# A change to a kernel

A Trainium2 kernel in raw Bass. Each change is traced through the code before it is run; then its result is given, and at the end why.

## The inputs

From the reference program:

~~~python
D_MODEL = 1024
BATCH = 1
SEQ = 512
DEPTH = 2
N_GROUPS = 4
GROUP_WIDTH = D_MODEL // N_GROUPS
D_MIX = N_GROUPS * GROUP_WIDTH
HEAD_DIM = 64
N_HEADS_G = GROUP_WIDTH // HEAD_DIM
RWKV_LORA = 32
RWKV_DECAY_SCALE = math.exp(-0.5)
RWKV_LNX_EPS = 64e-5
RWKV_IN = 3 * GROUP_WIDTH + 2 * RWKV_LORA
RWKV_COLS = RWKV_IN + GROUP_WIDTH
BRANCH_COLS = 4 * GROUP_WIDTH
W_IN_COLS = RWKV_COLS + 3 * BRANCH_COLS
CONV_WIDTH = 3
MOBA_BLOCK = 256
MOBA_TOPK = 3
MOBA_QBLOCK = 128
RET_CHUNK = 128
REL_BUCKETS = 32
REL_MAX_DIST = 128
NORM_EPS = 1e-6
kernel_name = "hymba_style_rwkv7_conv_moba_retnet_hybrid"
_drawn_inputs = setup_inputs
def setup_inputs(seed: int = 0) -> dict:
    key = jax.random.key(seed)
    ks = jax.random.split(key, 17)
    f32 = jnp.float32
    nrm = lambda k, shape: jax.random.normal(k, shape, f32)
    G, L = GROUP_WIDTH, RWKV_LORA
    return {
        "x": nrm(ks[0], (BATCH, SEQ, D_MODEL)),
        "norm_w": 1.0 + 0.02 * nrm(ks[1], (DEPTH, D_MODEL)),
        "w_in": nrm(ks[2], (DEPTH, D_MODEL, W_IN_COLS)) * D_MODEL ** -0.5,
        "w_out": nrm(ks[3], (DEPTH, D_MIX, D_MODEL)) * D_MIX ** -0.5,
        "rwkv_mu": jax.random.uniform(ks[4], (DEPTH, RWKV_IN), f32),
        "rwkv_w0": 0.5 * nrm(ks[5], (DEPTH, G)),
        "rwkv_w2": nrm(ks[6], (DEPTH, L, G)) * 0.5 * L ** -0.5,
        "rwkv_a0": 0.5 * nrm(ks[7], (DEPTH, G)),
        "rwkv_a2": nrm(ks[8], (DEPTH, L, G)) * 0.5 * L ** -0.5,
        "rwkv_k_k": 0.85 + 0.05 * nrm(ks[9], (DEPTH, G)),
        "rwkv_k_a": 1.0 + 0.05 * nrm(ks[10], (DEPTH, G)),
        "rwkv_r_k": 0.1 * nrm(ks[11], (DEPTH, N_HEADS_G, HEAD_DIM)),
        "rwkv_lnx_w": 1.0 + 0.02 * nrm(ks[12], (DEPTH, G)),
        "rwkv_lnx_b": 0.02 * nrm(ks[13], (DEPTH, G)),
        "conv_w": nrm(ks[14], (DEPTH, CONV_WIDTH, G)) * CONV_WIDTH ** -0.5,
        "rel_bias": 0.5 * nrm(ks[15], (REL_BUCKETS, N_HEADS_G)),
        "final_norm_w": 1.0 + 0.02 * nrm(ks[16], (D_MODEL,)),
    }
def setup_inputs(seed=0):
    import zlib
    import numpy as np
    out = dict(_drawn_inputs(seed))
    spreads = {}
    factors = {'rwkv_k_k': 8.0,
     'rwkv_lnx_w': 6.953,
     'rwkv_lnx_b': 6.882,
     'final_norm_w': 8.165,
     'rel_bias': 3.522}
    for name, (base, spread) in spreads.items():
        noise = np.random.default_rng([zlib.crc32(name.encode()), seed]).standard_normal(out[name].shape)
        drawn = base * np.exp(spread * noise) if base else spread * noise
        out[name] = __import__('jax').numpy.asarray(drawn.astype(out[name].dtype))
    for name, factor in factors.items():
        out[name] = (out[name] * factor).astype(out[name].dtype)
    return out
~~~

## The kernel

This version passes the check below. Parts that the changes do not touch are left out, as marked.

~~~python
import math
from contextlib import ExitStack
import numpy as np
import concourse.bass as bass
from concourse import mybir
F32 = mybir.dt.float32
F32R = mybir.dt.float32r
I32 = mybir.dt.int32
U8 = mybir.dt.uint8
ALU = mybir.AluOpType
ACT = mybir.ActivationFunctionType
AX_X = mybir.AxisListType.X
P = 128
DEPTH = 2
T = 512
D = 1024
G = 256
HEADS = 4
N = 64
NT = T // P
KT = D // P
CH = 64
NCH = T // CH
MATS = NT * HEADS
# ... lines 25 to 31 left out
LEVELS = [16, 32]
RAW, HI, LO = 3, 3, 3
DIST = T + P
RWKV, CONV, MOBA, RET = 0, 1088, 2112, 3136
TILE_COLS = {"wa": 768, "rwkv_g0": 832, "rwkv_g1": 960}
for _base, _names in ((RWKV, ("r", "k", "v")), (CONV, ("cb", "cc", "ch", "conv_g")),
                      (MOBA, ("mq", "mk", "mv", "moba_g")), (RET, ("rq", "rk", "rv", "ret_g"))):
    for _i, _n in enumerate(_names):
        for _p in range(2):
            TILE_COLS[f"{_n}{_p}"] = _base + G * _i + P * _p
TILES = ["k0", "k1", "wa", "r0", "r1", "v0", "v1", "rwkv_g0", "rwkv_g1",
# ... lines 43 to 48 stand in the diff
N_ROWS, N_PAR = 27, 35
MU_ROW = {"r0": 0, "r1": 1, "k0": 2, "k1": 3, "v0": 4, "v1": 5, "wa": 6}
MUC, HW0, HA0, KA2, KA1 = 0, 7, 9, 11, 13
N_DER = 15
CONSTS = [("ident", 128), ("eps", 2), ("one", 1), ("head_mean", 128), ("all_mean", 1), ("rot", 128), ("causal", 128),
          ("score_mask", 320), ("eye64", 64), ("k_decay", 16),
          ("chunk_reset", 512), ("cos", 512), ("sin", 512)]
COL, _at = {}, 0
for _n, _w in CONSTS:
# ... lines 58 to 64 stand in the diff
          ("kk_norm",), ("lora_tanh",), ("shift", "r1"), ("lora",), ("shift", "v0"), ("decay_scan",), ("shift", "v1"),
          ("decay_exp",), ("gate", "rwkv", 0), ("factors",), ("gate", "rwkv", 1)]
    s += [("copy", "rq0"), ("copy", "rq1"), ("bonus",), ("rotate", "rq0"), ("to_rows", "v"), ("copy", "rk0"), ("rotate", "rq1"),
          ("to_rows", "kap"), ("copy", "rk1"), ("rotate", "rk0"), ("to_rows", "bet"), ("copy", "rv0"), ("rotate", "rk1"),
          ("to_rows", "alp"), ("copy", "rv1"), ("scores", 0), ("scores", 1), ("to_rows", "rv"), ("gate", "ret", 0),
          ("scores", 2), ("scores", 3), ("gate", "ret", 1)]
    halves = []
    for kind, job in [("copy", j) for j in ("mq0", "mq1", "mk0", "mk1", "mv0", "mv1")] + [(("gate", "moba", 0), 0), (("gate", "moba", 1), 0)] \
            + [(("conv_c", 0), 0), (("conv_c", 1), 0), (("conv_h", 0), 0), (("conv_h", 1), 0), (("conv_b", 0), 0), (("conv_b", 1), 0),
               (("gate", "conv", 0), 0), (("gate", "conv", 1), 0)]:
# ... lines 75 to 102 stand in the diff
    s += [("split_y", k) for k in Y_ORDER[2:6]] + [("conv_out",)] + [("split_y", k) for k in Y_ORDER[6:]] + [("project_out", m) for m in range(KT)]
    return s
def project_name(step):
    kind = step[0]
    if kind == "gate":
        return f"{step[1]}_g{step[2]}"
    if kind in ("conv_c", "conv_h", "conv_b"):
        return {"conv_c": "cc", "conv_h": "ch", "conv_b": "cb"}[kind] + str(step[1])
    return step[1]
Y_ORDER = [6, 7, 4, 5, 0, 1, 2, 3]
STEPS = layer_steps()
def bank_jobs():
    pro = [("norm_cols", 7, 1)] + [(f"x_in{m}", m, 1) for m in range(KT)] + [("params0", 3, 1), ("params1", 4, 1)]
    layer = []
# ... lines 117 to 125 left out
    for step in STEPS:
        kind = step[0]
# ... lines 128 to 152 left out
        elif kind == "scores":
            for p in range(2):
                for hh in range(2):
                    any6(f"scores{step[1]}{p}{hh}")
# ... lines 157 to 166 stand in the diff
            g = step[1]
            if g == 2 or g == 10:
                layer.append((f"moba_y{g // 10}", 4, 1))
# ... lines 170 to 173 left out
        elif kind == "chunk_b":
            layer += [("b0", 5, 1), ("b1", 6, 1)]
        elif kind == "chunk_uw":
            layer += [(f"uw{t}", (7, 5, 6, 7)[t], 1) for t in range(NT)]
# ... lines 178 to 188 stand in the diff
            layer += [("y20", 5, 1), ("y21", 6, 1)]
        elif kind == "retain":
            i = step[1]
# ... lines 192 to 207 left out
def trunk_kernel(nc, x, norm_w, w_in, w_out, rwkv_mu, rwkv_w0, rwkv_w2, rwkv_a0, rwkv_a2, rwkv_k_k,
# ... lines 209 to 231 left out
    with ExitStack() as ctx:
# ... lines 233 to 236 left out
        act_hi = sb("act_hi", [P, KT, T], F32R)
        act_lo = sb("act_lo", [P, KT, T], F32R)
# ... lines 239 to 241 left out
        PG = 1040
# ... lines 243 to 246 left out
        par = sb("params", [P, DEPTH, N_PAR])
# ... lines 248 to 261 left out
        R, K, V, TH, TA, KN, PI = (pair(i) for i in (0, 1, 2, 3, 4, 5, 7))
# ... lines 263 to 268 left out
        rows = {n: page(i).rearrange("p (t c) -> p t c", t=NT)
                for n, i in (("bet", 13), ("kap", 14), ("v", 15), ("mv", 2), ("rv", 23))}
        SC = pages[:, 16 * PG:16 * PG + MATS * 320].rearrange("p (m c) -> p m c", m=MATS)
        MQ, MK = pair(4), pair(7)
        Ti, TiT, Xm = (page(i).rearrange("p (m c) -> p m c", m=MATS) for i in (3, 5, 6))
# ... lines 274 to 286 left out
        GT, HP, ST = (page(i).rearrange("p (a c i) -> p a c i", a=2, c=NCH) for i in (5, 3, 6))
        RSB, PB, PT = pair(1), pair(1), pair(10)
        Y1 = pair(24)
        CU = pages[:, 23 * PG:24 * PG].rearrange("p (a t) -> p a t", a=2)
        CA = pair(12)
        LNS, RY, RSQ = pair(11), pair(8), pair(24)
        sem = {}
        def s(name):
            if name not in sem:
                sem[name] = ctx.enter_context(nc.semaphore(name))
            return sem[name]
# ... lines 298 to 307 left out
        def at(name, layer, n=None):
            return s(name), layer * SIGNALS[name] + (SIGNALS[name] if n is None else n)
        def full(job, layer):
            b, nf, _, _ = locate(job, layer)
            return bank_full[b], nf + 1
        def read(job, layer, n=None):
            b, _, nr, readers = locate(job, layer)
            return bank_read[b], nr + (readers if n is None else n)
        def ps(job, layer):
            return bank[locate(job, layer)[0]]
        def done(job, layer):
            return bank_read[locate(job, layer)[0]]
# ... lines 320 to 324 left out
        def _(sp):
# ... lines 326 to 436 left out
        def _(pool):
# ... lines 438 to 448 left out
            for i in range(DEPTH * n_stream):
# ... lines 450 to 452 left out
                if i >= HI:
                    before = divmod(i - HI, n_stream)
# ... lines 455 to 459 left out
                if i >= LO:
                    before = divmod(i - LO, n_stream)
# ... lines 462 to 468 left out
        def _(pe):
            mm = pe.matmul
            def begin(job, layer):
                b, nf, nr, _ = locate(job, layer)
                if nr > 0:
                    pe.wait_ge(bank_read[b], nr)
                return bank[b]
            def end(ins, job, layer):
                ins.then_inc(bank_full[locate(job, layer)[0]], 1)
# ... lines 478 to 504 left out
            for layer in range(DEPTH):
                begun = set()
                def product(job, n):
                    i = layer * len(STREAM) + STREAM.index(job)
                    if n == 0:
# ... lines 510 to 523 stand in the diff
                    begun.add(job)
                    for n in range(KT // 2):
                        product(job, n)
                def second_half(job):
# ... lines 528 to 554 left out
                def gate(group, p):
# ... lines 556 to 580 left out
                def to_rows(what):
                    src = {"v": V, "kap": PI, "bet": TA, "alp": AR[:, 0], "mv": MVRAW, "rv": MVRAW}[what]
                    for p in range(2):
                        if what in ("mv", "rv"):
                            pe.wait_ge(*read(f"{what}{p}", layer))
                        elif what == "v":
                            pe.wait_ge(*read(f"v{p}", layer))
                        else:
                            pe.wait_ge(*at({"kap": "kappa", "bet": "beta", "alp": "alpha"}[what], layer))
# ... lines 590 to 593 left out
                def scores(t):
                    if t == 0:
                        pe.wait_ge(*at("rho", layer))
                    for p in range(2):
                        for hh in range(2):
# ... lines 599 to 607 left out
                            end(ins, job, layer)
                def inverse_x(n):
                    for g in range(2):
                        if n == LEVELS[0]:
# ... lines 612 to 641 stand in the diff
                    end(mm(b[:, :], const("rot"), RRAW[:, int(job[-1]), :], start=True, stop=True), f"rot_{job}", layer)
                def attend(g):
                    if 2 <= g:
# ... lines 645 to 655 left out
                    if 1 <= g <= 16:
                        pe.wait_ge(*at("prob_norm", layer, g))
# ... lines 658 to 680 left out
                def chunk_uw():
                    for q in range(2):
                        pe.wait_ge(*read(f"rows_alp{q}", layer))
                        pe.wait_ge(*read(f"b{q}", layer))
                        pe.wait_ge(*read(f"yt{LEVELS[-1]}_{q}", layer))
                    for t in range(NT):
# ... lines 687 to 691 left out
                        end(ins, f"uw{t}", layer)
                def chunk_g():
                    for t in range(NT):
                        pe.wait_ge(*read(f"uw{t}", layer))
# ... lines 696 to 732 stand in the diff
                            pe.wait_ge(*read(j, layer))
                        pe.wait_ge(*at("first_state", layer))
                    else:
                        pe.wait_ge(*read(f"chain{c - 1}", layer))
# ... lines 737 to 742 left out
                def chunk_y():
                    pe.wait_ge(*read(f"chain{NCH - 2}", layer))
# ... lines 745 to 753 left out
                def retain(i):
                    if i == 0:
                        pe.wait_ge(*at("rotated", layer))
# ... lines 757 to 770 left out
                def ln_mean():
# ... lines 772 to 775 left out
                def ln_var():
                    for p in range(2):
                        pe.wait_ge(*at("ln_sq", layer, p + 1))
                        b = begin(f"var{p}", layer)
                        end(mm(b[:, :], head_mean, LNS[:, p, :], start=True, stop=True), f"var{p}", layer)
                def ret_stat():
                    for p in range(2):
                        pe.wait_ge(*at("ret_sq", layer, p + 1))
                        b = begin(f"ret_ms{p}", layer)
                        end(mm(b[:, :], head_mean, RSQ[:, p, :], start=True, stop=True), f"ret_ms{p}", layer)
                def project_out(m):
                    project(f"out{m}")
                    for n in (m - 1, m) if m == KT - 1 else (m - 1,) if m > 0 else ():
                        if layer == DEPTH - 1:
                            row(n)
# ... lines 791 to 797 stand in the diff
                for name, *args in STEPS:
                    if name in run:
                        run[name](*args)
        @block.scalar
        def _(act):
            go = act.activation
# ... lines 804 to 808 left out
            for t in range(NT):
                act.wait_ge(s(f"x_loaded{t}"), 16)
                go(page(12), page(17 + t), ACT.Square, scale=D ** -0.5, accum_out=mean_sq[:, t:t + 1]).then_inc(s("x_mean"), 1)
                act.wait_ge(s("x_mean"), t + 1)
            go(root, mean_sq, ACT.Sqrt, bias=const("eps")[:, 0:1]).then_inc(s("root"), 1)
            for m in range(1, KT, 2):
                act.wait_ge(*full(f"x_in{m}", -1))
                go(XY[:, m, :], ps(f"x_in{m}", -1)[:, :], ACT.Copy).then_inc(done(f"x_in{m}", -1), 1)
            def square_x(layer, m):
# ... lines 818 to 820 left out
                go(half(24, m % 2), XY[:, m, :], ACT.Square).then_inc(s("x_sq"), 1)
            for layer in range(DEPTH + 1):
                if layer > 0:
                    act.wait_ge(*full("stat", layer - 1))
                    go(root, ps("stat", layer - 1)[:, 0:NT], ACT.Sqrt, bias=const("eps")[:, 0:1]).then_inc(done("stat", layer - 1), 1)
# ... lines 826 to 870 left out
                def gate(group, p):
# ... lines 872 to 891 left out
                def to_rows(what):
# ... lines 893 to 907 left out
                def inverse_x(n):
                    for g in range(2):
                        act.wait_ge(*full(f"x{n}_{g}", layer))
                        if n > LEVELS[0]:
                            act.wait_ge(*full(f"yt{n // 2}_{g}", layer))
                        go(Xm[:, 8 * g:8 * g + 8, :], ps(f"x{n}_{g}", layer)[:, :].rearrange("p (m c) -> p m c", m=8), ACT.Copy)\
                            .then_inc(done(f"x{n}_{g}", layer), 1)
                def attend(g):
                    if 1 <= g <= 16:
                        w = ((g - 1) % NT + 1) * P
                        act.wait_ge(*full(f"pt{g - 1}", layer))
                        go(PT[:, g % 2, 0:w], ps(f"pt{g - 1}", layer)[:, 0:w], ACT.Copy).then_inc(done(f"pt{g - 1}", layer), 1)
                    if g <= 15:
                        pb = PB[:, g % 2, 0:(g % NT + 1) * P]
                        act.wait_ge(*at("logit_max", layer, g + 1))
                        go(pb, pb, ACT.Exp, bias=small[:, g % 2:g % 2 + 1], accum_out=small[:, 2 + g % 2:3 + g % 2]).then_inc(s("prob"), 1)
                def conv_c(p):
# ... lines 925 to 927 left out
                    go(CU[:, p, 2:T + 2], ps(f"cc{p}", layer)[:, :], ACT.Copy).then_inc(done(f"cc{p}", layer), 1)
# ... lines 929 to 933 left out
                def chunk_uw():
                    for t in range(NT):
                        act.wait_ge(*full(f"uw{t}", layer))
# ... lines 937 to 950 stand in the diff
                    for u in (2 * i, 2 * i + 1) if i < 8 else ():
                        w = T - u % NT * P
                        if w > P:
# ... lines 954 to 956 left out
                def retain_out(p):
                    act.wait_ge(*full(f"ret_y{p}", layer))
                    go(RSQ[:, p, :], ps(f"ret_y{p}", layer)[:, :], ACT.Square).then_inc(s("ret_sq"), 1)
                    go(RY[:, p, :], ps(f"ret_y{p}", layer)[:, :], ACT.Copy).then_inc(done(f"ret_y{p}", layer), 1)
                def ln_square():
                    for p in range(2):
                        act.wait_ge(*read(f"mean{p}", layer))
                        go(LNS[:, p, :], Y1[:, p, :], ACT.Square).then_inc(s("ln_sq"), 1)
                def ln_var():
                    for p in range(2):
                        act.wait_ge(*full(f"var{p}", layer))
                        go(LNS[:, p, :], ps(f"var{p}", layer)[:, :], ACT.Sqrt, bias=const("eps")[:, 1:2]).then_inc(done(f"var{p}", layer), 1)
                def ret_root():
                    for p in range(2):
# ... lines 971 to 978 stand in the diff
                        act.wait_ge(*at({0: "y_rwkv", 1: "y_conv", 3: "y_ret"}[k // 2], layer, k % 2 + 1))
                    go(act_hi[:, k, :], XY[:, k, :], ACT.Copy).then_inc(s("y_hi"), 1)
                def project_out(m):
# ... lines 982 to 984 left out
                run = dict(norm=norm, shift=shift, kk_square=kk_square, kk_norm=kk_norm, lora_tanh=lora_tanh, lora=lora,
                           decay_exp=decay_exp, gate=gate, copy=copy, to_rows=to_rows,
                           inverse_x=inverse_x, attend=attend, conv_c=conv_c, chunk_b=chunk_b,
                           chunk_uw=chunk_uw, chunk_y1=chunk_y1, retain=retain, retain_out=retain_out,
                           ln_square=ln_square, ln_var=ln_var, ret_root=ret_root, split_y=split_y, project_out=project_out)
# ... lines 990 to 993 left out
        def _(dve):
            tt, ts, stt = dve.tensor_tensor, dve.tensor_scalar, dve.scalar_tensor_tensor
            n_step = [0]
            def mark(ins):
                n_step[0] += 1
                ins.then_inc(s("dve_step"), 1)
                return n_step[0]
            def link(ins):
                dve.wait_ge(s("dve_step"), mark(ins))
# ... lines 1003 to 1019 left out
            for layer in range(DEPTH + 1):
# ... lines 1021 to 1104 left out
                def bonus():
                    for p in range(2):
                        dve.wait_ge(*full(f"bonus{p}", layer))
                        stt(R[:, p, :], ps(f"bonus{p}", layer)[:, :], 64.0, V[:, p, :], ALU.mult, ALU.mult).then_inc(done(f"bonus{p}", layer), 1)
                def gate(group, p):
# ... lines 1110 to 1112 left out
                    stt(XY[:, k, :], XY[:, k, :], 1.0, ps(job, layer)[:, :], ALU.add, ALU.mult).then_inc(done(job, layer), 1)
                def scores(t):
                    for p in range(2):
                        for hh in range(2):
                            job = f"scores{t}{p}{hh}"
                            dve.wait_ge(*full(job, layer))
                            tt(SC[:, t * HEADS + 2 * p + hh, :], ps(job, layer)[:, 0:320], const("score_mask"), ALU.mult).then_inc(done(job, layer), 1)
                def mask(level, transposed, n):
                    return lmask[:, transposed, LEVELS.index(level), :].unsqueeze(1).to_broadcast([P, n, CH])
                def block_rows(part):
# ... lines 1123 to 1127 left out
                    for i in range(*((1, 8), (8, 12), (12, BLK))[part]):
                        prod = AT_prod[:, 0:i, 0:i]
                        link(tt(prod, T_blk[:, 0:i, 0:i].rearrange("p j k -> p k j"), A_blk[:, i:i + 1, 0:i].to_broadcast([P, i, i]), ALU.mult))
                        link(dve.tensor_reduce(T_blk[:, i, 0:i], prod, AX_X, ALU.add))
                    if part == 2:
                        dve.tensor_copy(TT_blk, T_blk.rearrange("p i j -> p j i")).then_inc(s("blocks_done"), 1)
# ... lines 1134 to 1143 stand in the diff
                def rotate(job):
                    p = int(job[-1])
                    j = ["rq0", "rq1", "rk0", "rk1"].index(job)
# ... lines 1147 to 1153 left out
                    tt(raw, ps(f"rot_{job}", layer)[:, :], const("sin"), ALU.mult).then_inc(done(f"rot_{job}", layer), 1)
                    dve.wait_ge(*read(f"rot_{job}", layer))
                    tt(dst, dst, raw, ALU.add).then_inc(s("rotated"), 1)
                def attend(g):
                    if g > 15:
                        return
                    h, _, _, qb = unit(g)
# ... lines 1161 to 1165 left out
                    stt(pb, ps(f"s{g}", layer)[:, 0:w], 0.125, bias[:, h, T - w:T], ALU.mult, ALU.add).then_inc(done(f"s{g}", layer), 1)
                    dve.wait_ge(*read(f"s{g}", layer))
                    dve.tensor_reduce(small[:, g % 2:g % 2 + 1], pb, AX_X, ALU.max, negate=True).then_inc(s("logit_max"), 1)
                    dve.wait_ge(*at("prob", layer, g + 1))
# ... lines 1170 to 1175 left out
                def finish_tile(k, y):
                    return stt(XY[:, k, :], y, 0.5, XY[:, k, :], ALU.mult, ALU.mult)
# ... lines 1178 to 1181 left out
                def conv_h(p):
                    dve.wait_ge(*full(f"ch{p}", layer))
                    dve.wait_ge(*read(f"cc{p}", layer))
                    tt(CU[:, p, 2:T + 2], CU[:, p, 2:T + 2], ps(f"ch{p}", layer)[:, :], ALU.mult).then_inc(done(f"ch{p}", layer), 1)
                    dve.wait_ge(*read(f"ch{p}", layer))
                    dve.wait_ge(*at("conv_pad", layer))
# ... lines 1188 to 1191 left out
                def conv_b(p):
                    dve.wait_ge(*full(f"cb{p}", layer))
                    tt(CA[:, p, :], CA[:, p, :], ps(f"cb{p}", layer)[:, :], ALU.mult).then_inc(done(f"cb{p}", layer), 1)
                def conv_out():
                    for p in range(2):
                        dve.wait_ge(*read(f"conv_g{p}", layer))
                        dve.wait_ge(*read(f"cb{p}", layer))
                        finish_tile(2 + p, CA[:, p, :]).then_inc(s("y_conv"), 1)
                par8 = lambda v, c: v.rearrange("p a (t x) i -> p a t x i", x=2)[:, :, :, c, :]
                chunk_ps = lambda j: ps(j, layer)[:, :].rearrange("p (a t i) -> p a t i", a=2, i=N)
                def chunk_g():
                    for c in range(2):
                        dve.wait_ge(*full(f"g{c}", layer))
# ... lines 1205 to 1220 stand in the diff
                        dve.wait_ge(*full(f"q{c}", layer))
                        for p in range(2):
                            ins = tt(rho[:, p, :, c, :], rho[:, p, :, c, :], chunk_ps(f"q{c}")[:, p], ALU.add)
                        ins.then_inc(done(f"q{c}", layer), 1)
                def chain(c):
                    dve.wait_ge(*full(f"chain{c}", layer))
# ... lines 1227 to 1229 left out
                    ins.then_inc(done(f"chain{c}", layer), 1)
                def chunk_y():
                    for c in range(2):
                        dve.wait_ge(*read(f"y1{c}", layer))
                    for p in range(2):
                        dve.wait_ge(*full(f"y2{p}", layer))
                        tt(Y1[:, p, CH:T], Y1[:, p, CH:T], ps(f"y2{p}", layer)[:, CH:T], ALU.add).then_inc(done(f"y2{p}", layer), 1)
# ... lines 1237 to 1241 left out
                def ln_mean():
                    for p in range(2):
                        dve.wait_ge(*full(f"mean{p}", layer))
                        tt(Y1[:, p, :], Y1[:, p, :], ps(f"mean{p}", layer)[:, :], ALU.subtract).then_inc(done(f"mean{p}", layer), 1)
                def ret_stat():
                    dve.wait_ge(s("ret_eps"), 16 * (layer + 1))
# ... lines 1248 to 1256 stand in the diff
                    dve.wait_ge(s("dve_step"), n_step[0])
# ... lines 1258 to 1276 stand in the diff
                def project_out(m):
                    dve.wait_ge(*full(f"out{m}", layer))
                    dve.wait_ge(s(f"x_back{m}"), 16 * (layer + 1))
                    tt(XY[:, m, :], XY[:, m, :], ps(f"out{m}", layer)[:, :], ALU.add).then_inc(done(f"out{m}", layer), 1)
                    if layer == DEPTH - 1:
# ... lines 1282 to 1288 stand in the diff
                           ln_recip=ln_recip, ln_scale=ln_scale, rwkv_finish=rwkv_finish, split_y=split_y,
                           project_out=project_out, decay_exp=pads)
                for name, *args in STEPS:
# ... lines 1292 to 1333 left out
def kernel(**inputs):
# ... lines 1335 to 1339 left out
    def give(name, a):
        a = _np.ascontiguousarray(a)
        arrays[f"in_{name}_dram"] = a
        args.append(nc.dram_tensor(f"in_{name}_dram", a.shape, mybir.dt.from_np(a.dtype), kind="ExternalInput").ap())
# ... lines 1344 to 1347 left out
    args.append(nc.dram_tensor("x_scratch", (KT, P, T), F32, kind="Internal").ap())
    args.append(nc.dram_tensor("bias_scratch", (HEADS, P, DIST + 1), F32, kind="Internal").ap())
    for n in ("a_scratch", "t_scratch", "tt_scratch"):
        args.append(nc.dram_tensor(n, (MATS, P, CH), F32, kind="Internal").ap())
    args.append(nc.dram_tensor("out_0_dram", (1, T, D), F32, kind="ExternalOutput").ap())
# ... lines 1353 to 1355 left out
~~~

## The check

Each version is built for the chip and then run in the instruction-level simulator with its race detector on. The run must end, and the outputs must be finite and agree with the reference within bounds. A version can fail by a data race, a semaphore race, a deadlock, NaN or inf, wrong values, a read of memory that it has not written, or a refusal by the build. The simulator fills memory that was never written with NaN and refuses most reads of bytes that still belong to an earlier tile. The race detector takes semaphore waits and drains, with what follows from them, as order. Queue order serves between TensorE's matmuls and transposes, except in the row-tile case below; on another engine it does not order a compute instruction's write after an earlier compute instruction's read, whatever the distance. It also counts as data races, when nothing orders them, two engines on one PSUM bank and 32-partition quadrant, reads included; two matmuls from different row tiles of one tiling mode into one bank and quadrant; and two Pool instructions in which different Q7 cores both read or both write the same 16 partitions, the cores being counted from each operand's start partition. A wait on an engine's compute instruction covers its earlier compute instructions. Most reads of SBUF or PSUM bytes last written under another tensor's name are refused, padding included.

## Change 1, to the kernel above

~~~diff
--- before.py
+++ after.py
@@ -43,6 +43,7 @@
          "rq0", "rq1", "rk0", "rk1", "rv0", "rv1", "ret_g0", "ret_g1",
          "mq0", "mq1", "mk0", "mk1", "mv0", "mv1", "moba_g0", "moba_g1",
          "cc0", "cc1", "ch0", "ch1", "cb0", "cb1", "conv_g0", "conv_g1"]
+LAST_TILE = TILES[-1]
 OUT_TILES = [f"out{m}" for m in range(KT)]
 STREAM = TILES + OUT_TILES
 MU, W0, A0, KKP, KAP, RKP, LNW, LNB, CONVW, NORMW = 0, 7, 9, 11, 13, 15, 17, 19, 21, 27
@@ -58,7 +59,6 @@
     COL[_n] = (_at, _at + _w)
     _at += _w
 N_CONST = _at
-INV0 = 5
 def layer_steps():
     s = [("norm",), ("k_pair",)]
     s += [("shift", "k0"), ("shift", "k1"), ("shift", "wa"), ("kk_square",), ("shift", "r0"),
@@ -75,28 +75,29 @@
         step = (kind, job) if kind == "copy" else kind
         halves += [("first_half", project_name(step)), step]
     between = [[] for _ in halves]
-    inverse = [(kind, n) for n in LEVELS for kind in ("inverse_x", "inverse_y")]
-    for i in range(3):
-        between[i].append(("block_rows", i))
-    for i, step in enumerate(inverse):
-        between[INV0 + i].append(step)
     for i in range(9):
         between[i].append(("retain", i))
-    between[4].append(("retain_out", 0))
-    between[8].append(("retain_out", 1))
-    between[9].append(("ret_stat",))
+    for i in range(3):
+        between[1 + i].append(("block_rows", i))
     between[3] += [("chunk_b",)]
-    between[10] += [("ret_root",), ("ret_recip", 0)]
-    between[11] += [("chunk_uw",), ("to_rows", "mv"), ("ret_recip", 1)]
-    after = {1: [("chunk_g",)], 2: [("chunk_h",)], 3: [("chunk_q",), ("chain", 1)], 4: [("chunk_y1",), ("chain", 2)], 5: [("chain", 3)],
-             6: [("chain", 4)], 7: [("chain", 5)], 8: [("chain", 6)], 9: [("chunk_y",)], 10: [("ln_mean",)], 11: [("ln_square",)],
-             12: [("ln_var",)], 13: [("ln_recip", 0)], 14: [("ln_recip", 1)], 15: [("ln_scale",)], 16: [("rwkv_finish",)], 17: []}
+    between[4] += [("retain_out", 0)]
+    for i, step in enumerate([("inverse_x", 16), ("inverse_y", 16), ("inverse_yt", 16), ("inverse_x", 32), ("inverse_yt", 32)]):
+        between[5 + i].insert(0, step)
+    between[8] += [("retain_out", 1)]
+    between[9] += [("ret_stat",)]
+    between[10] += [("chunk_uw",), ("to_rows", "mv"), ("ret_root",)]
+    before = {1: [("chunk_g",)], 2: [("chunk_h", 0)], 3: [("chunk_h", 1)], 4: [("chunk_q",), ("chain", 1)],
+              5: [("chunk_y1", 0), ("chain", 2)], 6: [("chunk_y1", 1), ("chain", 3)], 7: [("chain", 4)], 8: [("chain", 5)],
+              9: [("chain", 6)], 10: [("chunk_y",)], 11: [("ln_mean",)], 12: [("ln_var",)]}
+    after = {0: [("ret_recip", 0)], 1: [("ret_recip", 1)], 2: [("ret_recip", 2)], 3: [("ret_recip", 3), ("ret_finish",)],
+             11: [("ln_square",)], 12: [("ln_recip", 0)], 13: [("ln_recip", 1), ("ln_recip", 2)],
+             14: [("ln_recip", 3), ("ln_scale", 0)], 15: [("ln_scale", 1), ("rwkv_finish", 0)], 16: [("rwkv_finish", 1)]}
     for g in range(18):
-        between[11 + g] += after.get(g, [])
+        between[11 + g] += before.get(g, [])
         between[11 + g] += [("attend", g)]
         if g in (9, 17):
             between[11 + g].append(("attend_out", g // 10))
-    between[13].append(("ret_finish",))
+        between[11 + g] += after.get(g, [])
     for h, extra in zip(halves, between):
         s += [h] + extra
     s = s[:-1] + [("second_half", "conv_g1")] + [("split_y", k) for k in Y_ORDER[:2]] + [s[-1]]
@@ -157,10 +158,9 @@
         elif kind == "inverse_x":
             layer += [(f"x{step[1]}_0", 5, 1), (f"x{step[1]}_1", 6, 1)]
         elif kind == "inverse_y":
-            for g in range(2):
-                if step[1] != LEVELS[-1]:
-                    layer.append((f"y{step[1]}_{g}", 5 + g, 1))
-                layer.append((f"yt{step[1]}_{g}", 7, 1))
+            layer += [(f"y{step[1]}_0", 5, 1), (f"y{step[1]}_1", 6, 1)]
+        elif kind == "inverse_yt":
+            layer += [(f"yt{step[1]}_0", 7, 1), (f"yt{step[1]}_1", 5, 1)]
         elif kind == "rotate":
             any6(f"rot_{step[1]}")
         elif kind == "attend":
@@ -178,11 +178,11 @@
         elif kind == "chunk_g":
             layer += [("g0", 5, 1), ("g1", 6, 1)]
         elif kind == "chunk_h":
-            layer += [("h0", 7, 1), ("h1", 5, 1)]
+            layer.append((f"h{step[1]}", 7 - 2 * step[1], 1))
         elif kind == "chunk_q":
             layer += [("q0", 6, 1), ("q1", 7, 1)]
         elif kind == "chunk_y1":
-            layer += [("y10", 5, 1), ("y11", 6, 1)]
+            layer.append((f"y1{step[1]}", 5 + step[1], 1))
         elif kind == "chain":
             layer.append((f"chain{step[1]}", 7, 1))
         elif kind == "chunk_y":
@@ -510,14 +510,16 @@
                         pe.wait_ge(s("w_split"), i + 1)
                         begin(job, layer)
                     is_out = job in OUT_TILES
-                    k = Y_ORDER[n] if is_out else n
+                    k = Y_ORDER[n] if is_out or job == LAST_TILE else n
                     if job in ("k0", "out0"):
                         pe.wait_ge(*at("y_split" if is_out else "h_split", layer, n + 1))
                     b = ps(job, layer)
                     hi, lo = w_hi[:, i % HI, k, :], w_lo[:, i % LO, k, :]
                     mm(b[:, :], hi, act_hi[:, k, :], start=n == 0, stop=False)
-                    mm(b[:, :], hi, act_lo[:, k, :], start=False, stop=False)
-                    ins = mm(b[:, :], lo, act_hi[:, k, :], start=False, stop=n == KT - 1)
+                    mm(b[:, :], lo, act_hi[:, k, :], start=False, stop=False)
+                    ins = mm(b[:, :], hi, act_lo[:, k, :], start=False, stop=n == KT - 1)
+                    if job == LAST_TILE and n < KT - 1:
+                        ins.then_inc(s("h_used"), 1)
                     if n == KT - 1:
                         end(ins, job, layer)
                 def first_half(job):
@@ -612,30 +614,24 @@
                             pe.wait_ge(s("t_back"), 32 * (layer + 1))
                         else:
                             pe.wait_ge(*read(f"y{n // 2}_{g}", layer))
-                        b = begin(f"x{n}_{g}", layer)
-                        for i in range(8):
-                            for c in range(2):
-                                r = slice(64 * c, 64 * c + 64)
-                                ins = mm(b[r, i * CH:(i + 1) * CH], SC[r, 8 * g + i, 128:192], Ti[r, 8 * g + i, :], start=True, stop=True)
-                        end(ins, f"x{n}_{g}", layer)
+                        each_matrix(f"x{n}_{g}", SC[:, :, 128:192], Ti, g)
                 def inverse_y(n):
+                    for g in range(2):
+                        pe.wait_ge(*read(f"x{n}_{g}", layer))
+                        each_matrix(f"y{n}_{g}", TiT, Xm, g)
+                def inverse_yt(n):
                     for g in range(2):
                         pe.wait_ge(*read(f"x{n}_{g}", layer))
                         if n > LEVELS[0]:
                             pe.wait_ge(*read(f"yt{n // 2}_{g}", layer))
-                        if n != LEVELS[-1]:
-                            b = begin(f"y{n}_{g}", layer)
-                            for i in range(8):
-                                for c in range(2):
-                                    r = slice(64 * c, 64 * c + 64)
-                                    ins = mm(b[r, i * CH:(i + 1) * CH], TiT[r, 8 * g + i, :], Xm[r, 8 * g + i, :], start=True, stop=True)
-                            end(ins, f"y{n}_{g}", layer)
-                        b = begin(f"yt{n}_{g}", layer)
-                        for i in range(8):
-                            for c in range(2):
-                                r = slice(64 * c, 64 * c + 64)
-                                ins = mm(b[r, i * CH:(i + 1) * CH], Xm[r, 8 * g + i, :], TiT[r, 8 * g + i, :], start=True, stop=True)
-                        end(ins, f"yt{n}_{g}", layer)
+                        each_matrix(f"yt{n}_{g}", Xm, TiT, g)
+                def each_matrix(job, lhs, rhs, g):
+                    b = begin(job, layer)
+                    for i in range(8):
+                        for c in range(2):
+                            r = slice(64 * c, 64 * c + 64)
+                            ins = mm(b[r, i * CH:(i + 1) * CH], lhs[r, 8 * g + i, :], rhs[r, 8 * g + i, :], start=True, stop=True)
+                    end(ins, job, layer)
                 def rotate(job):
                     pe.wait_ge(*read(job, layer))
                     b = begin(f"rot_{job}", layer)
@@ -696,37 +692,38 @@
                     for q in range(2):
                         pe.wait_ge(*read(f"rows_bet{q}", layer))
                         pe.wait_ge(*read(f"rows_kap{q}", layer))
-                    by_chunk("g")
-                def chunk_h():
-                    by_chunk("h")
+                    by_chunk("g", 0)
+                    by_chunk("g", 1)
+                def chunk_h(c):
+                    by_chunk("h", c)
                 def chunk_q():
-                    by_chunk("q")
-                def chunk_y1():
-                    by_chunk("y")
-                def by_chunk(what):
+                    by_chunk("q", 0)
+                    by_chunk("q", 1)
+                def chunk_y1(c):
+                    by_chunk("y", c)
+                def by_chunk(what, c):
                     U, W = UW[:, :, 0, :], UW[:, :, 1, :]
-                    for c in range(2):
-                        job = f"{what}{c}" if what != "y" else f"y1{c}"
-                        b = begin(job, layer)
-                        r = slice(64 * c, 64 * c + 64)
-                        for p in range(2):
-                            for t in range(NT):
-                                for hh in range(2):
-                                    h = 2 * p + hh
-                                    m = t * HEADS + h
-                                    o = b[64 * hh:64 * hh + 64, (p * NT + t) * CH:(p * NT + t + 1) * CH]
-                                    bet, kap, v = (rows[x][r, t, h * N:(h + 1) * N] for x in ("bet", "kap", "v"))
-                                    if what == "g":
-                                        ins = mm(o, W[r, m, :], bet, start=True, stop=True)
-                                    elif what == "q":
-                                        ins = mm(o, W[r, m, :], SC[r, m, 192:256], start=True, stop=True)
-                                    elif what == "h":
-                                        mm(o, kap, v, start=True, stop=False)
-                                        ins = mm(o, bet, U[r, m, :], start=False, stop=True)
-                                    else:
-                                        mm(o, v, SC[r, m, 64:128], start=True, stop=False)
-                                        ins = mm(o, U[r, m, :], SC[r, m, 192:256], start=False, stop=True)
-                        end(ins, job, layer)
+                    job = f"{what}{c}" if what != "y" else f"y1{c}"
+                    b = begin(job, layer)
+                    r = slice(64 * c, 64 * c + 64)
+                    for p in range(2):
+                        for t in range(NT):
+                            for hh in range(2):
+                                h = 2 * p + hh
+                                m = t * HEADS + h
+                                o = b[64 * hh:64 * hh + 64, (p * NT + t) * CH:(p * NT + t + 1) * CH]
+                                bet, kap, v = (rows[x][r, t, h * N:(h + 1) * N] for x in ("bet", "kap", "v"))
+                                if what == "g":
+                                    ins = mm(o, W[r, m, :], bet, start=True, stop=True)
+                                elif what == "q":
+                                    ins = mm(o, W[r, m, :], SC[r, m, 192:256], start=True, stop=True)
+                                elif what == "h":
+                                    mm(o, kap, v, start=True, stop=False)
+                                    ins = mm(o, bet, U[r, m, :], start=False, stop=True)
+                                else:
+                                    mm(o, v, SC[r, m, 64:128], start=True, stop=False)
+                                    ins = mm(o, U[r, m, :], SC[r, m, 192:256], start=False, stop=True)
+                    end(ins, job, layer)
                 def chain(c):
                     if c == 1:
                         for j in ("g0", "g1"):
@@ -791,7 +788,7 @@
                         stat(layer, n)
                 run = dict(norm=norm, k_pair=k_pair, first_half=first_half, second_half=second_half, shift=shift, copy=copy, gate=gate, conv_c=conv_c, conv_h=conv_h,
                            conv_b=conv_b, kk_square=kk_square, lora=lora, bonus=bonus, to_rows=to_rows, scores=scores,
-                           inverse_x=inverse_x, inverse_y=inverse_y, rotate=rotate, attend=attend,
+                           inverse_x=inverse_x, inverse_y=inverse_y, inverse_yt=inverse_yt, rotate=rotate, attend=attend,
                            chunk_b=chunk_b, chunk_uw=chunk_uw, chunk_g=chunk_g, chunk_h=chunk_h, chunk_q=chunk_q, chunk_y1=chunk_y1,
                            chain=chain, chunk_y=chunk_y, retain=retain,
                            ln_mean=ln_mean, ln_var=ln_var, ret_stat=ret_stat, project_out=project_out)
@@ -937,14 +934,14 @@
                         go(UW[:, t * HEADS:(t + 1) * HEADS, :, :],
                            ps(f"uw{t}", layer)[:, :].rearrange("p (m x i) -> p m x i", m=HEADS, x=2), ACT.Copy)\
                             .then_inc(done(f"uw{t}", layer), 1)
-                def chunk_y1():
-                    act.wait_ge(*at("y_ret", layer))
-                    for c in range(2):
-                        act.wait_ge(*full(f"y1{c}", layer))
-                        for p in range(2):
-                            ins = go(Y1[:, p, :].rearrange("p (t c i) -> p t c i", c=2, i=CH)[:, :, c, :],
-                                     ps(f"y1{c}", layer)[:, p * 256:(p + 1) * 256].rearrange("p (t i) -> p t i", i=CH), ACT.Copy)
-                        ins.then_inc(done(f"y1{c}", layer), 1)
+                def chunk_y1(c):
+                    if c == 0:
+                        act.wait_ge(*at("y_ret", layer))
+                    act.wait_ge(*full(f"y1{c}", layer))
+                    for p in range(2):
+                        ins = go(Y1[:, p, :].rearrange("p (t c i) -> p t c i", c=2, i=CH)[:, :, c, :],
+                                 ps(f"y1{c}", layer)[:, p * 256:(p + 1) * 256].rearrange("p (t i) -> p t i", i=CH), ACT.Copy)
+                    ins.then_inc(done(f"y1{c}", layer), 1)
                 def retain(i):
                     if layer == 0 and i == 0:
                         act.wait_ge(s("const_b"), 16 * 4)
@@ -971,8 +968,11 @@
                         act.wait_ge(*read(f"ret_ms{p}", layer))
                         go(RSQ[:, p, :], RSQ[:, p, :], ACT.Sqrt).then_inc(s("ret_root"), 1)
                 def split_y(k):
-                    if k == Y_ORDER[0]:
-                        act.wait_ge(*full("conv_g1", layer))
+                    n = Y_ORDER.index(k)
+                    if n < KT - 1:
+                        act.wait_ge(s("h_used"), layer * (KT - 1) + n + 1)
+                    else:
+                        act.wait_ge(*full(LAST_TILE, layer))
                     if k // 2 == 2:
                         act.wait_ge(*read(f"moba_y{k % 2}", layer))
                     else:
@@ -1134,10 +1134,12 @@
                 def inverse_y(n):
                     for g in range(2):
                         m8 = slice(8 * g, 8 * g + 8)
-                        if n != LEVELS[-1]:
-                            dve.wait_ge(*full(f"y{n}_{g}", layer))
-                            dve.copy_predicated(Ti[:, m8, :], mask(n, 0, 8), ps(f"y{n}_{g}", layer)[:, :].rearrange("p (m c) -> p m c", m=8))\
-                                .then_inc(done(f"y{n}_{g}", layer), 1)
+                        dve.wait_ge(*full(f"y{n}_{g}", layer))
+                        dve.copy_predicated(Ti[:, m8, :], mask(n, 0, 8), ps(f"y{n}_{g}", layer)[:, :].rearrange("p (m c) -> p m c", m=8))\
+                            .then_inc(done(f"y{n}_{g}", layer), 1)
+                def inverse_yt(n):
+                    for g in range(2):
+                        m8 = slice(8 * g, 8 * g + 8)
                         dve.wait_ge(*full(f"yt{n}_{g}", layer))
                         dve.copy_predicated(TiT[:, m8, :], mask(n, 1, 8), ps(f"yt{n}_{g}", layer)[:, :].rearrange("p (m c) -> p m c", m=8))\
                             .then_inc(done(f"yt{n}_{g}", layer), 1)
@@ -1205,16 +1207,16 @@
                         for p in range(2):
                             ins = tt(par8(GT, c)[:, p], chunk_ps(f"g{c}")[:, p], const("eye64").unsqueeze(1).to_broadcast([P, NT, N]), ALU.add)
                         ins.then_inc(done(f"g{c}", layer), 1)
-                def chunk_h():
+                def chunk_h(c):
                     we = w_end[:].rearrange("p a (t x) -> p a t x", x=2)
-                    for c in range(2):
-                        dve.wait_ge(*full(f"h{c}", layer))
-                        for p in range(2):
-                            ins = tt(par8(HP, c)[:, p], chunk_ps(f"h{c}")[:, p], we[:, p, :, c].unsqueeze(2).to_broadcast([P, NT, N]), ALU.mult)
-                        ins.then_inc(done(f"h{c}", layer), 1)
-                    for c in range(2):
-                        dve.wait_ge(*read(f"h{c}", layer))
-                    dve.tensor_copy(ST[:, :, 1, :], HP[:, :, 0, :]).then_inc(s("first_state"), 1)
+                    dve.wait_ge(*full(f"h{c}", layer))
+                    for p in range(2):
+                        ins = tt(par8(HP, c)[:, p], chunk_ps(f"h{c}")[:, p], we[:, p, :, c].unsqueeze(2).to_broadcast([P, NT, N]), ALU.mult)
+                    ins.then_inc(done(f"h{c}", layer), 1)
+                    if c == 1:
+                        for j in range(2):
+                            dve.wait_ge(*read(f"h{j}", layer))
+                        dve.tensor_copy(ST[:, :, 1, :], HP[:, :, 0, :]).then_inc(s("first_state"), 1)
                 def chunk_q():
                     rho = AR[:, 1].rearrange("p a (t x i) -> p a t x i", x=2, i=CH)
                     for c in range(2):
@@ -1248,9 +1250,11 @@
                     for p in range(2):
                         dve.wait_ge(*full(f"ret_ms{p}", layer))
                         tt(RSQ[:, p, :], ps(f"ret_ms{p}", layer)[:, :], eps_page[:, p * T:(p + 1) * T], ALU.add).then_inc(done(f"ret_ms{p}", layer), 1)
-                def ret_recip(p):
+                def ret_recip(i):
+                    p, a = divmod(i, 2)
                     dve.wait_ge(*at("ret_root", layer, p + 1))
-                    mark(dve.reciprocal(RSQ[:, p, :], RSQ[:, p, :]))
+                    v = RSQ[:, p, a * T // 2:(a + 1) * T // 2]
+                    mark(dve.reciprocal(v, v))
                 def ret_finish():
                     for p in range(2):
                         dve.wait_ge(*read(f"ret_y{p}", layer))
@@ -1258,19 +1262,20 @@
                     link(tt(RY, RY, RSQ, ALU.mult))
                     for p in range(2):
                         finish_tile(6 + p, RY[:, p, :]).then_inc(s("y_ret"), 1)
-                def ln_recip(p):
+                def ln_recip(i):
+                    p, a = divmod(i, 2)
                     dve.wait_ge(*read(f"var{p}", layer))
-                    mark(dve.reciprocal(LNS[:, p, :], LNS[:, p, :]))
-                def ln_scale():
+                    v = LNS[:, p, a * T // 2:(a + 1) * T // 2]
+                    mark(dve.reciprocal(v, v))
+                def ln_scale(p):
                     dve.wait_ge(s("dve_step"), n_step[0])
-                    link(tt(Y1, Y1, LNS, ALU.mult))
-                def rwkv_finish():
-                    for p in range(2):
-                        mark(ts(Y1[:, p, :], Y1[:, p, :], par[:, layer, LNW + p:LNW + p + 1], par[:, layer, LNB + p:LNB + p + 1], ALU.mult, ALU.add))
+                    y = Y1[:, p, :]
+                    link(tt(y, y, LNS[:, p, :], ALU.mult))
+                    mark(ts(y, y, par[:, layer, LNW + p:LNW + p + 1], par[:, layer, LNB + p:LNB + p + 1], ALU.mult, ALU.add))
+                def rwkv_finish(p):
                     dve.wait_ge(s("dve_step"), n_step[0])
-                    link(tt(Y1, Y1, R, ALU.add))
-                    for p in range(2):
-                        finish_tile(p, Y1[:, p, :]).then_inc(s("y_rwkv"), 1)
+                    link(tt(Y1[:, p, :], Y1[:, p, :], R[:, p, :], ALU.add))
+                    finish_tile(p, Y1[:, p, :]).then_inc(s("y_rwkv"), 1)
                 def split_y(k):
                     dve.wait_ge(*at("y_hi", layer, Y_ORDER.index(k) + 1))
                     tt(act_lo[:, k, :], XY[:, k, :], act_hi[:, k, :].bitcast(F32), ALU.subtract).then_inc(s("y_split"), 1)
@@ -1282,7 +1287,7 @@
                         for n in (m - 1, m) if m == KT - 1 else (m - 1,) if m > 0 else ():
                             evacuate_row(n)
                 run = dict(norm=norm, shift=shift, kk_norm=kk_norm, decay_scan=decay_scan, factors=factors, bonus=bonus,
-                           gate=gate, scores=scores, block_rows=block_rows, inverse_y=inverse_y, rotate=rotate,
+                           gate=gate, scores=scores, block_rows=block_rows, inverse_y=inverse_y, inverse_yt=inverse_yt, rotate=rotate,
                            attend=attend, attend_out=attend_out, conv_c=conv_c, conv_h=conv_h, conv_b=conv_b,
                            conv_out=conv_out, chunk_g=chunk_g, chunk_h=chunk_h, chunk_q=chunk_q, chain=chain, chunk_y=chunk_y,
                            retain=retain, ln_mean=ln_mean, ret_stat=ret_stat, ret_recip=ret_recip, ret_finish=ret_finish,
~~~

### Trace

1. The diff, hunk by hunk.
 - Names: adds `LAST_TILE = TILES[-1]` ("conv_g1"); drops `INV0`.
 - `layer_steps`: `block_rows` moves to `between[1..3]`. The inverse steps become five, in `between[5..9]`. `chunk_uw`, `to_rows mv` and `ret_root` go to `between[10]`. Chunk, layer-norm and reciprocal work is split over `before` and `after` around `attend`.
 - `bank_jobs`: y16 takes banks 5, 6; yt takes 7, 5; h0/h1 take 7/5, now one per step; y10/y11 take 5/6.
 - `product`: last tile uses `Y_ORDER`; two matmuls swap; `h_used` is incremented for n < 7.
 - PE inverse: split into `inverse_y`, `inverse_yt`, `each_matrix`.
 - PE chunk: `by_chunk(what, c)` handles one c.
 - PE run table gains `inverse_yt`.
 - ACT: `chunk_y1(c)` touches Y1; `split_y` waits on `h_used` and writes act_hi.
 - DVE: `inverse_y`/`inverse_yt` write Ti/TiT; `chunk_h(c)` writes HP and ST.
 - DVE: half-width reciprocals on RSQ and LNS; `ln_scale(p)`, `rwkv_finish(p)` on Y1; run table.

2. Names and widths. LAST_TILE exists before `STREAM`. `h_used` is created by `s()`. The reciprocal slices run over 0:256 and 256:512, from `a * T // 2`. Divmod of 0..3 gives each (p, a) once. These are SBUF operands in place on VectorE, and legal.

3. Does the last tile still sum all k? For n = 0..7, k = 6,7,4,5,0,1,2,3, each once, with `start=n == 0` on the first matmul and `stop=n == KT - 1` on the third. The swap changes only addition order. This is sound.

4. Can ACT overwrite act_hi while a matmul still reads it? `h_used` sits on the third matmul of product n, which reads `act_lo[:, k, :]`. The Trainium skill's tensor engine page says matmuls complete in program order, so it also covers the act_hi reads. For k=6 in layer 0 the wait is 0+0+1 = 1; for k=2 it is 7; for k=3 it is `full(LAST_TILE)`. In layer 1 the first is 8. The seven increments per layer match `layer * (KT - 1)`. Earlier tiles precede conv_g1 on PE. DVE's act_lo write follows `y_hi`, hence the same wait.

5. Does splitting the inverse lose a wait? x16 waits `t_back`. y16_g waits read x16_g. yt16_g waits the same. ACT's x32 copy into Xm waits `full(yt16_g)`, behind y16_g in PE order. The Ti write waits full y16_g, after x16_g has read Ti. The TiT write waits full yt16_g, after y16_g has read TiT. x32 waits read y16_g; yt32 waits read yt16_g. No y32 job exists, and nobody waits for it. The bank 7→5 move of yt_1 is matched by `begin`, which takes its counts from `locate`.

6. Chunk steps. h0 and h1 are consumed by `chunk_h(0)` and `chunk_h(1)`, and `first_state` is incremented once, for c == 1, after reads of both. The chain for c=1 in `before[4]` follows chunk_h(1) in `before[3]`. The order holds. The page assigned to UW is in left-out lines.

7. Now the new places of steps in the list. The loop appends two entries per job: `halves += [("first_half", project_name(step)), step]`. With jobs mq0, mq1, mk0, mk1, mv0, mv1 first, the indices are:
 - mq0: 0 first half, 1 copy.
 - mq1: 2, 3.
 - mk0: 4, 5.
 - mk1: 6, 7.
 - mv0: 8, 9.
 - mv1: 10 first half, 11 copy.
 The emission is `for h, extra in zip(halves, between): s += [h] + extra`, so `between[10]` runs after first_half mv1 and before ("copy", "mv1").

8. Is anything in `between[10]` dependent on the mv1 copy? It holds chunk_uw, to_rows mv and ret_root. PE's `to_rows("mv")` has, for p in 0, 1: `if what in ("mv", "rv"): pe.wait_ge(*read(f"{what}{p}", layer))`. For p=0, mv0 was copied at index 9. For p=1 it needs the reader's increment for mv1.

9. Who gives that increment? `read` returns `nr + readers` on `bank_read[b]`, with nr the reads of jobs earlier in that bank. Only the evacuation of mv1 can bring the last count; later users of the bank cannot begin before it. ACT has a `copy` entry in its run table, and evacuation needs `full("mv1")`. That is issued by `end` only when `n == KT - 1`, so at n=7. `first_half` covers `for n in range(KT // 2)`, n = 0..3. Products 4..7 belong to the second half, in the copy step, index 11.

10. Can PE reach n=4..7 of mv1 before the wait? PE runs `for name, *args in STEPS` in one stream: first_half mv1, chunk_uw, to_rows mv, then copy mv1. Before the change, to_rows mv sat in `between[11]`, behind copy mv1. Now PE waits inside to_rows for a read of a bank whose last matmul is later in its own stream. ACT walks the same STEPS, so its copy of mv1 also lies behind its own to_rows mv step. The body of PE's `copy` is left out, but no printed step between 10 and 11 completes mv1, and `begun` records only that its first half was issued.

11. Could a left-out part break the cycle? The job list, emission loop, first-half bounds and wait are all printed. A different holder of the mv1 increment would still need a completed mv1 product, which is not issued. The cycle is closed in layer 0, on every schedule.

12. Remaining places. In `between[3]`, block_rows(2) precedes chunk_b, keeping their order; x16 in `between[5]` waits `t_back`. SP's DMA lines are left out. ret_stat at 9 precedes ret_root at 10, and ret_recip 0..3 after attends 0..3 precede ret_finish. y_ret comes before ACT's chunk_y1(0) at index 16.

13. LN order: ln_var at 23, ln_recip 0 at 23, 1 and 2 at 24, 3 and ln_scale(0) at 25. ln_scale(0) waits all of `dve_step`. ln_scale(1) and rwkv_finish(0) share index 26; rwkv_finish waits for the marked `ts`, and links its add before finish_tile. No race is visible here.

14. Weighing. The reuse of act_hi is covered by `h_used`, and the inverse buffers keep their order. The misplaced `to_rows mv` is certain: PE waits for a read of mv1 ahead of the matmuls that finish mv1. Nothing printed fails earlier, so a deadlock in the first layer is forecast.

Verdict before the run: it deadlocks (chance of passing: 4 in 100).

### Result

The version deadlocked.

~~~text
DeadlockException: Deadlock detected!
simulate(): machine quiescent with 19 timeline(s) still parked — deadlock:
  core 0 I-175: parked on SemWait { wait: SyncWait { sync_type: semaphore, id: 129, ant_name: Some("w_split"), wait_mode: sem_ge_imm, wait_value: Some(26), wait_reg: None }, receive_overhead_ns: 0 }
  core 0 I-2348: parked on SemWait { wait: SyncWait { sync_type: semaphore, id: 108, ant_name: Some("bank0_read"), wait_mode: sem_ge_imm, wait_value: Some(19), wait_reg: None }, receive_overhead_ns: 12 }
  core 0 I-5741: parked on SemWait { wait: SyncWait { sync_type: semaphore, id: 105, ant_name: Some("bank5_full"), wait_mode: sem_ge_imm, wait_value: Some(15), wait_reg: None }, receive_overhead_ns: 4 }
  core 0 I-641: parked on SemWait { wait: SyncWait { sync_type: semaphore, id: 100, ant_name: Some("bank0_full"), wait_mode: sem_ge_imm, wait_value: Some(13), wait_reg: None }, receive_overhead_ns: 35 }
  core 0 I-6518: parked on SemWait { wait: SyncWait { sync_type: semaphore, id: 102, ant_name: Some("bank2_full"), wait_mode: sem_ge_imm, wait_value: Some(19), wait_reg: None }, receive_overhead_ns: 7 }
[cut]
~~~

## Trying a fix

Steps 7 to 11 found this fault. I-2348, parked on bank0_read at 19, fits PE's wait for mv1 inside to_rows. I-641, parked on bank0_full at 13, is likely a slot reuse behind the unfinished mv1 product. The message is cut.

~~~diff
--- before.py
+++ after.py
@@ -86,6 +86,6 @@
     between[8] += [("retain_out", 1)]
     between[9] += [("ret_stat",)]
-    between[10] += [("chunk_uw",), ("to_rows", "mv"), ("ret_root",)]
-    before = {1: [("chunk_g",)], 2: [("chunk_h", 0)], 3: [("chunk_h", 1)], 4: [("chunk_q",), ("chain", 1)],
+    between[10] += [("chunk_uw",), ("ret_root",)]
+    before = {0: [("to_rows", "mv")], 1: [("chunk_g",)], 2: [("chunk_h", 0)], 3: [("chunk_h", 1)], 4: [("chunk_q",), ("chain", 1)],
               5: [("chunk_y1", 0), ("chain", 2)], 6: [("chunk_y1", 1), ("chain", 3)], 7: [("chain", 4)], 8: [("chain", 5)],
               9: [("chain", 6)], 10: [("chunk_y",)], 11: [("ln_mean",)], 12: [("ln_var",)]}
~~~

The before entry for g = 0 lands in between[11], behind the copy of mv1 and ahead of attend(0), where the rows stood before the change. PE then issues products 4 to 7 of mv1 before waiting for its read. Bank counts follow from STEPS. The remaining risk is chunk_uw, still one place earlier, whose UW page is not printed, and any race that the deadlock hid. Chance of passing: 80 in 100.

The patched version passed the check.

The pass confirms that the cycle is gone and that nothing behind it fails the check; the patched version was not run on a chip. The patch cures the fault and adds no wait. It gives up only the earlier place of `to_rows mv`; `chunk_uw` keeps its earlier place, and `ret_root` stays in `between[10]`, where it stood before the change. Reading I-641 as slot reuse rests on left-out Pool lines, and the pass does not test it.

## Why change 1 failed

The deciding rule comes from the code: TensorE runs one stream in `STEPS` order, so it has to issue the work of its own that leads to a signal before it waits for that signal. In the kernel before the change, `("to_rows", "mv")` stood in `between[11]`, after the copy step. The cycle is in the program itself, so a chip would hang too (not run); the Trainium skill's page on debugging hangs lists unsatisfiable semaphore waits as a cause.

The trace in hindsight. Steps 7 to 10 decided it, and they hold. The body of TensorE's `copy` is left out; step 10 relied on the printed structure for the second half, and the deadlock agrees. The result settles the doubt in step 11 about another holder of the increment. The patched version keeps the `h_used`, inverse, chunk and reciprocal changes, so the check raised nothing against them together, nor against the unprinted page of `UW` in step 6.

To carry over. When a step is moved in a list that several engines walk and a matmul product is issued in two halves, check that no engine waits for that product's evacuation ahead of work in its own stream that leads to it, as TensorE did here ahead of the second half.
